# A change to a kernel

A Trainium2 kernel in Tile for eight cores. Each change is traced through the code before it is run; then its result is given, and at the end why.

## The inputs

From the reference program:

~~~python
D_MODEL = 2048
BATCH = 1
SEQ = 256
DEPTH = 1
N_META = 16
CHUNK = 64
MIX_WIDTH = D_MODEL
GLA_WIDTH = MIX_WIDTH // 2
POOL_WIDTH = MIX_WIDTH - GLA_WIDTH
GLA_HEADS = 4
GLA_DV = GLA_WIDTH // GLA_HEADS
GLA_DK = GLA_DV // 2
GLA_KW = GLA_HEADS * GLA_DK
GATE_RANK = 16
GATE_TAU = 16.0
POOL_WINDOWS = (2, 4, 8, 16)
POOL_GROUPS = len(POOL_WINDOWS)
POOL_GC = POOL_WIDTH // POOL_GROUPS
D_FF = 4 * D_MODEL
EPS = 1e-6
SPLIT_POINTS = (
    GLA_KW,
    2 * GLA_KW,
    2 * GLA_KW + GLA_WIDTH,
    2 * GLA_KW + 2 * GLA_WIDTH,
    2 * GLA_KW + 2 * GLA_WIDTH + GATE_RANK,
)
D_IN = 2 * GLA_KW + 2 * GLA_WIDTH + GATE_RANK + POOL_WIDTH
kernel_name = "hybrid_gla_multiscale_pool_meta"
_drawn_inputs = setup_float32
def setup_float32(seed: int = 0) -> dict:
    key = jax.random.key(0)
    ks = jax.random.split(key, 16)
    f32 = jnp.float32
    nrm = lambda k, shape, s: jax.random.normal(k, shape, f32) * s
    return {
        "x": nrm(ks[0], (BATCH, SEQ, D_MODEL), 1.0),
        "meta_tokens": nrm(ks[1], (N_META, D_MODEL), 1.0),
        "norm1_w": 1.0 + nrm(ks[2], (DEPTH, D_MODEL), 0.02),
        "w_in": nrm(ks[3], (DEPTH, D_MODEL, D_IN), D_MODEL ** -0.5),
        "gate_w2": nrm(ks[4], (DEPTH, GATE_RANK, GLA_KW), GATE_RANK ** -0.5),
        "gate_b": nrm(ks[5], (DEPTH, GLA_KW), 0.1),
        "gla_norm_w": 1.0 + nrm(ks[6], (DEPTH, GLA_DV), 0.02),
        "pool_w": nrm(ks[7], (DEPTH, POOL_GROUPS, POOL_GC, POOL_GC), POOL_GC ** -0.5),
        "pool_scale": 1.0 + nrm(ks[8], (DEPTH, POOL_WIDTH), 0.1),
        "w_out": nrm(ks[9], (DEPTH, MIX_WIDTH, D_MODEL), MIX_WIDTH ** -0.5),
        "norm2_w": 1.0 + nrm(ks[10], (DEPTH, D_MODEL), 0.02),
        "mlp_w1": nrm(ks[11], (DEPTH, D_MODEL, D_FF), D_MODEL ** -0.5),
        "mlp_w2": nrm(ks[12], (DEPTH, D_FF, D_MODEL), D_FF ** -0.5),
        "final_norm_w": 1.0 + nrm(ks[13], (D_MODEL,), 0.02),
    }
def setup_float32(seed=0):
    import zlib
    import numpy as np
    out = dict(_drawn_inputs(seed))
    spreads = {}
    factors = {'norm1_w': 3.012,
     'gate_b': 3.486,
     'gla_norm_w': 20.308,
     'norm2_w': 10.806,
     'final_norm_w': 21.343,
     'pool_scale': 3.202}
    for name, (base, spread) in spreads.items():
        noise = np.random.default_rng([zlib.crc32(name.encode()), seed]).standard_normal(out[name].shape)
        drawn = base * np.exp(spread * noise) if base else spread * noise
        out[name] = __import__('jax').numpy.asarray(drawn.astype(out[name].dtype))
    for name, factor in factors.items():
        out[name] = (out[name] * factor).astype(out[name].dtype)
    return out
def setup_inputs():
    return {k: jnp.asarray(v).astype(jnp.bfloat16) for k, v in setup_float32(0).items()}
~~~

## The kernel

This version passes the check below.

~~~python
import math
import ml_dtypes
import numpy as np
from concourse import mybir, bass
F32 = mybir.dt.float32
BF = mybir.dt.bfloat16
I32 = mybir.dt.int32
ALU = mybir.AluOpType
ACTF = mybir.ActivationFunctionType
AX = mybir.AxisListType
GROUPS = [list(range(8))]
EPS = 1e-6
D = 2048
KT = 16
def input_shard_spec():
    ax = ("core_a", "core_b", "hbm")
    head = ("core_a", "core_b")
    return {
        "gate_w2": (None, None, head),
        "gate_b": (None, head),
        "gla_norm_w": (None, "hbm"),
        "pool_w": (None, head, "hbm", None),
        "pool_scale": (None, head),
        "w_out": (None, None, ax),
        "norm2_w": (None, ax),
        "mlp_w1": (None, None, ax),
        "mlp_w2": (None, ax, None),
        "final_norm_w": (ax,),
    }
def _tables():
    ident = np.eye(128, dtype=np.float32)
    causal = (np.arange(128)[:, None] <= np.arange(128)[None, :]).astype(np.float32)
    sel8 = np.zeros((128, 16), np.float32)
    for p in range(128):
        sel8[p, p // 8] = 1.0
    common = np.concatenate([ident, causal, sel8], axis=1)
    per = np.zeros((8, 128, 258), np.float32)
    per16 = np.zeros((8, 16, 128), np.float32)
    for pid in range(8):
        w = (2, 4, 8, 16)[pid // 2]
        cur = np.zeros((128, 128), np.float32)
        prev = np.zeros((128, 128), np.float32)
        for t in range(128):
            for u in range(t - w + 1, t + 1):
                if u >= 0:
                    cur[u, t] += 1.0 / w
                else:
                    prev[128 + u, t] += 1.0 / w
            cur[t, t] -= 1.0
        per[pid, :, 0:128] = cur
        per[pid, :, 128:256] = prev
        per[pid, :, 256 + pid // 4] = 1.0
        per16[pid] = prev[112:128]
    return common.astype(ml_dtypes.bfloat16), per.astype(ml_dtypes.bfloat16), per16.astype(ml_dtypes.bfloat16)
def kernel(tc, ins, outs):
    nc = tc.nc
    x, meta, w_in = ins["x"], ins["meta_tokens"], ins["w_in"]
    out = outs[0]
    common_np, per_np, per16_np = _tables()
    c_tab = nc.inline_tensor(common_np, name="common_table")
    p_tab = nc.inline_tensor(per_np, name="core_table")
    p16_tab = nc.inline_tensor(per16_np, name="meta_table")
    from contextlib import ExitStack
    with ExitStack() as es:
        W = es.enter_context(tc.sbuf_pool(name="w", bufs=1))
        psT = es.enter_context(tc.psum_pool(name="psT", bufs=4))
        psA = es.enter_context(tc.psum_pool(name="psA", bufs=4))
        def sb(shape, dt, name, tag=None):
            return W.tile(shape, dt, name=name, tag=tag or name)
        def ptf(shape, name):
            return psT.tile(shape, F32, name=name, tag="T")
        def pt(shape, dt, name):
            return psT.tile(shape, dt, name=name, tag="T")
        def pa(shape, name):
            return psA.tile(shape, F32, name=name, tag="A")
        NB = 4
        C0 = 192
        NR = [144, 128]
        COL = [0, 144]
        poolG = [sb([128, 8, 256], BF, f"poolG{b}") for b in range(2)]
        glaG = [sb([128, 8, 130], BF, f"glaG{b}") for b in range(2)]
        hG = [sb([128, 8, 258], BF, f"hG{b}") for b in range(2)]
        rG = [[sb([128, 8, 64], BF, f"rG{b}_{j}") for j in range(NB)] for b in range(2)]
        fG = [[sb([128, 8, C0], BF, f"fGa{b}"), sb([128, 8, 260 - C0], BF, f"fGb{b}")] for b in range(2)]
        pP = [sb([128, 16, NR[b]], BF, f"pP{b}") for b in range(2)]
        rA = [sb([128, 8, NR[b]], BF, f"rA{b}") for b in range(2)]
        rB = [sb([128, 8, NR[b]], BF, f"rB{b}") for b in range(2)]
        shared = [t[:] for t in rA + rB + poolG + glaG + hG + rG[0] + rG[1] + fG[0] + fG[1]]
        cc = es.enter_context(tc.collective(replica_groups=GROUPS, shared_outs=shared, sems=22))
        es.enter_context(tc.manual_schedule())
        sems = list(cc.sems)
        def gather(dst, src):
            s = sems.pop()
            inc = cc.remote_dma_broadcast_einops(dst[:].bitcast(I32), src[:].bitcast(I32), remote_sem=s, repeat="R p f -> S p R f")
            cc.wait_inc(s, inc, acquire=[dst[:]])
        def a2a(dst, src):
            s = sems.pop()
            inc = cc.remote_dma_broadcast_einops(dst[:], src, remote_sem=s, rearrange="R p S c -> S p R c")
            cc.wait_inc(s, inc, acquire=[dst[:]])
        AHEAD = 3
        HOLD_AT = 5
        stream = []
        hold = {}
        def paced(out_, in_):
            d = nc.sync.dma_start(out=out_, in_=in_)
            if len(stream) in hold:
                tc.add_manual_dep(d.ins, hold[len(stream)].ins.name,
                                  mybir.DependencyInfo(mybir.DependencyClass.Sync, mybir.DependencyReason.DATA), reason="exchange first")
            if len(stream) >= AHEAD:
                tc.add_manual_dep(d.ins, stream[-AHEAD].ins.name,
                                  mybir.DependencyInfo(mybir.DependencyClass.Sync, mybir.DependencyReason.DATA), reason="pace")
            stream.append(d)
        ctab = sb([128, 272], BF, "ctab")
        xb = [sb([128, D], BF, f"x{b}") for b in range(2)]
        xm = sb([16, D], BF, "xm")
        xm8 = sb([128, 256], BF, "xm8")
        n1r = sb([16, 128], BF, "n1r")
        wg = sb([128, KT, 16], BF, "wg")
        win = sb([128, KT, 512], BF, "win")
        gw2 = sb([16, 128], BF, "gw2")
        gbr = sb([1, 128], BF, "gbr")
        vecs = sb([5, 128], BF, "vecs")
        ptab = sb([128, 258], BF, "ptab")
        tprev16 = sb([16, 128], BF, "ptab16")
        pw = sb([128, 256], BF, "pw")
        wv = w_in[0].rearrange("(k p) c -> p k c", p=128)
        nc.scalar.dma_start(out=ctab[:], in_=c_tab[:, :])
        nc.scalar.dma_start(out=n1r[:], in_=ins["norm1_w"][0, :].rearrange("(k p) -> k p", p=128))
        nc.scalar.dma_start(out=xm8[:], in_=meta[:, :].rearrange("r (c f) -> (r c) f", f=256))
        nc.scalar.preload_act_table_set("natural_log_exp_and_others")
        def load_x(b):
            for hf in range(2):
                nc.sync.dma_start(out=xb[b][:, hf * 1024:hf * 1024 + 1024], in_=x[0, b * 128:b * 128 + 128, hf * 1024:hf * 1024 + 1024])
        load_x(0)
        nc.sync.dma_start(out=xm[:], in_=meta[:, :])
        pid = nc.sync.partition_id()
        col = pid * 512 + (pid + 2) // 8 * 16
        def load_win(k0, k1):
            nc.sync.dma_start(out=win[:, k0:k1, :], in_=wv[:, k0:k1, bass.ds(col, 512)])
        load_win(0, 4)
        nc.sync.dma_start(out=wg[:], in_=wv[:, :, 3072:3088])
        load_win(4, 9)
        nc.sync.dma_start(out=gw2[:], in_=ins["gate_w2"][0, :, :])
        nc.sync.dma_start(out=gbr[:], in_=ins["gate_b"][:, :])
        load_win(9, 14)
        load_win(14, 16)
        nc.sync.dma_start(out=ptab[:], in_=p_tab[bass.ds(pid, 1), :, :].rearrange("a p c -> p (a c)"))
        nc.sync.dma_start(out=tprev16[:], in_=p16_tab[bass.ds(pid, 1), :, :].rearrange("a p c -> p (a c)"))
        nc.sync.dma_start(out=vecs[0:1, :], in_=ins["gla_norm_w"][:, :])
        nc.sync.dma_start(out=vecs[1:3, :], in_=ins["pool_scale"][0, :].rearrange("(a p) -> a p", p=128))
        nc.sync.dma_start(out=vecs[3:5, :], in_=ins["norm2_w"][0, :].rearrange("(a p) -> a p", p=128))
        load_x(1)
        nc.sync.dma_start(out=pw[:], in_=ins["pool_w"][0, 0, :, :])
        wo = sb([128, 16, 256], BF, "wo")
        wov = ins["w_out"][0].rearrange("(k p) c -> p k c", p=128)
        xr = sb([128, 2, 256], BF, "xr")
        fnw = sb([128, 256], BF, "fnw")
        fnws = sb([128, 256], F32, "fnws")
        w1 = [sb([128, KT, 256], BF, f"w1_{i}") for i in range(4)]
        w1v = ins["mlp_w1"][0].rearrange("(k p) c -> p k c", p=128)
        w2 = [sb([128, 2, D], BF, f"w2_{i}") for i in range(2)]
        w2v = ins["mlp_w2"][0].rearrange("(m p) c -> p m c", p=128)
        def load_w2(i, dst):
            for m in range(2):
                for c in range(0, D, 1024):
                    paced(dst[:, m, c:c + 1024], w2v[:, 2 * i + m, c:c + 1024])
        def load_weights():
            paced(xr[:], x[0].rearrange("(b p) c -> p b c", p=128)[:, :, bass.ds(pid * 256, 256)])
            for k in (8, 12, 0, 4):
                paced(wo[:, k:k + 4], wov[:, k:k + 4])
            for i in range(4):
                for k in range(0, KT, 4):
                    paced(w1[i][:, k:k + 4], w1v[:, k:k + 4, i * 256:(i + 1) * 256])
            for i in range(2):
                load_w2(i, w2[i])
        zero = sb([128, 256], BF, "zero")
        nc.vector.memset(zero[:], 0.0)
        def warm(n):
            ps = pt([128, 256], F32, "warm")
            for _ in range(n):
                nc.tensor.matmul(ps[:], zero[:, 0:128], zero[:], start=True, stop=True)
        onesf = sb([128, 128], F32, "onesf")
        nc.gpsimd.memset(onesf[:], 1.0)
        onesb = sb([128, 272], BF, "onesb")
        nc.gpsimd.memset(onesb[:], 1.0)
        epsb = {}
        for n_ in (256, D):
            epsb[n_] = sb([128, 1], F32, f"eps{n_}")
            nc.gpsimd.memset(epsb[n_][:], n_ * EPS)
        sT = [sb([128, 128], BF, f"sT{b}") for b in range(2)]
        for b in range(2):
            nc.gpsimd.memset(sT[b][:], 0.0)
        ident = ctab[:, 0:128]
        identf = sb([128, 128], F32, "identf")
        causal = sb([128, 128], I32, "causal")
        sel8 = sb([128, 16], F32, "sel8")
        nc.gpsimd.tensor_copy(sel8[:], ctab[:, 256:272])
        nc.gpsimd.tensor_copy(identf[:], ident)
        nc.gpsimd.tensor_copy(causal[:], ctab[:, 128:256])
        b80 = sb([128, 1], F32, "b80")
        nc.gpsimd.memset(b80[:], 80.0)
        tcur, tprev = ptab[:, 0:128], ptab[:, 128:256]
        flags = sb([128, 2], F32, "flags")
        mIb = [sb([128, 128], BF, f"mI{i}") for i in range(2)]
        mI = [t[:] for t in mIb]
        def half_selectors():
            nc.gpsimd.tensor_copy(flags[:], ptab[:, 256:258])
            for i in range(2):
                nc.gpsimd.tensor_scalar(out=mI[i], in0=ident, scalar1=flags[:, i:i + 1], scalar2=None, op0=ALU.mult)
        def vec_cols(src, n, name, scale=1.0):
            ps = pt([128, 16], BF, "psvec")
            nc.tensor.transpose(ps[:, 0:n], src[0:n, :], ident[0:n, 0:n])
            t = sb([128, n], F32, name)
            nc.vector.tensor_scalar(out=t[:], in0=ps[:, 0:n], scalar1=scale, scalar2=None, op0=ALU.mult)
            return t
        xT = sb([128, KT, 272], BF, "xT")
        junk = sb([128, D], BF, "junk")
        R = sb([128, 272], F32, "R")
        rm = sb([16, 1], F32, "rm")
        def rsq(dst, src, n):
            nc.scalar.activation(dst, src, ACTF.Ln, bias=epsb[n][0:dst.shape[0], :])
            nc.scalar.activation(dst, dst, ACTF.Exp, scale=-0.5)
        def trans_x(b, half):
            ps = pt([128, 8, 128], BF, "psx")
            for k8 in range(8):
                k = half * 8 + k8
                nc.tensor.transpose(ps[:, k8, :], xb[b][:, k * 128:(k + 1) * 128], ident)
            return ps
        def evac_x(b, half, ps, act=False, q=None):
            c0 = 16 + 128 * b
            if q is not None:
                k0 = 8 * half + 4 * q
                nc.vector.tensor_tensor(out=xT[:, k0:k0 + 4, c0:c0 + 128], in0=ps[:, 4 * q:4 * q + 4],
                                        in1=n1[:, k0:k0 + 4].unsqueeze(2).to_broadcast([128, 4, 128]), op=ALU.mult)
            elif act:
                for k8 in range(8):
                    nc.scalar.activation(xT[:, 8 * half + k8, c0:c0 + 128], ps[:, k8, :], ACTF.Copy, scale=n1[:, 8 * half + k8:8 * half + k8 + 1])
            else:
                nc.vector.tensor_tensor(out=xT[:, 8 * half:8 * half + 8, c0:c0 + 128], in0=ps[:],
                                        in1=n1[:, 8 * half:8 * half + 8].unsqueeze(2).to_broadcast([128, 8, 128]), op=ALU.mult)
        ss = sb([128, 2], F32, "ss")
        rs = sb([128, 2], F32, "rs")
        ssm = sb([128, 1], F32, "ssm")
        rstd = [rs[:, b:b + 1] for b in range(2)]
        def stats(b):
            nc.scalar.activation(junk[:], xb[b][:], ACTF.Square, accum_out=ss[:, b:b + 1])
        def stats_meta():
            nc.scalar.activation(junk[:, 0:256], xm8[:], ACTF.Square, accum_out=ssm[:])
            psz = pt([16, 1], F32, "psz")
            nc.tensor.matmul(psz[:], sel8[:], ssm[:], start=True, stop=True)
            return psz
        def make_R(b):
            ps = pt([128, 144], F32, "psR")
            if b == 0:
                nc.tensor.matmul(ps[:, 0:16], rm[:].to_broadcast([16, 128]), identf[0:16, 0:16], start=True, stop=True)
            nc.tensor.matmul(ps[:, 16:144], rstd[b].to_broadcast([128, 128]), identf[:], start=True, stop=True)
            lo = 16 * b
            nc.vector.tensor_copy(R[:, 16 + 128 * b - 16 + lo:144 + 128 * b], ps[:, lo:144])
        COL = [0, 144]
        def proj_mm(ps, b, blk, k0, k1):
            n, c0 = NR[b], COL[b]
            for k in range(k0, k1):
                nc.tensor.matmul(ps, win[:, k, blk * 128:blk * 128 + 128], xT[:, k, c0:c0 + n], start=(k == 0), stop=(k == KT - 1))
        def send_proj(b, pss):
            n = NR[b]
            pay = pP[b]
            dst = pay[:, 0:8, :].rearrange("p (i d) c -> p i d c", d=2)
            nb = 4 // len(pss)
            for t, ps in enumerate(pss):
                src = ps.unsqueeze(2).to_broadcast([128, nb, 2, n])
                if t % 2 == 0:
                    nc.scalar.copy(dst[:, t * nb:(t + 1) * nb], src)
                else:
                    nc.vector.tensor_copy(dst[:, t * nb:(t + 1) * nb], src)
            a2a(rA[b], pay[:, 0:8, :])
            two = pay[:].rearrange("p (h s two) c -> p h s two c", h=2, two=2)
            last = nc.vector.tensor_copy(two[:, 1, :, 0, :], two[:, 0, :, 0, :])
            a2a(rB[b], pay[:].rearrange("p (s two) c -> p s two c", two=2)[:, :, 0, :])
            return last
        nat_m = sb([16, 256], BF, "nat_m")
        nat = [sb([128, 256], BF, f"nat{b}") for b in range(2)]
        def natural_mm(b, meta_rows=False, pool=None):
            o = 0 if meta_rows else NR[b] - 128
            n = 16 if meta_rows else 128
            ps = (pool or pa)([n, 2, 128], "psn")
            for vi in range(2):
                for i in range(2):
                    nc.tensor.matmul(ps[:, vi, :], rB[b][:, 2 + 4 * vi + i, o:o + n], mI[i], start=(i == 0), stop=(i == 1))
            return ps[:].rearrange("p a c -> p (a c)")
        LNQS = -0.5 * math.log(128.0)
        EQ2 = sb([128, 256], F32, "EQ")
        EK2 = sb([128, 256], F32, "EK")
        EQ = [EQ2[:, 128 * b:128 * b + 128] for b in range(2)]
        EK = [EK2[:, 128 * b:128 * b + 128] for b in range(2)]
        sc = sb([128, 4], F32, "sc")
        bias = sb([128, 4], F32, "bias")
        Em = sb([128, 16], F32, "Em")
        gT = sb([16, 272], BF, "gT")
        glr_m = sb([16, 16], BF, "glr_m")
        glr = sb([128, 2, 16], BF, "glr")
        psgl = {}
        def gate_proj(g):
            n, c0 = (16, 0) if g == 0 else (128, 128 * g - 112)
            psgl[g] = pt([128, 16], F32, "psgl")
            for k in range(KT):
                nc.tensor.matmul(psgl[g][0:n, :], xT[:, k, c0:c0 + n], wg[:, k, :], start=(k == 0), stop=(k == KT - 1))
        def gate_in(b):
            if b == 0:
                nc.vector.tensor_scalar(out=glr_m[:], in0=psgl[0][0:16, :], scalar1=rm[:], scalar2=None, op0=ALU.mult)
            nc.vector.tensor_scalar(out=glr[:, b, :], in0=psgl[1 + b][:], scalar1=rstd[b], scalar2=None, op0=ALU.mult)
            ps = pt([16, 144], BF, "psgT")
            if b == 0:
                nc.tensor.transpose(ps[:, 0:16], glr_m[:], ident[0:16, 0:16])
            nc.tensor.transpose(ps[:, 16:144], glr[:, b, :], ident)
            lo = 16 * b
            nc.vector.tensor_copy(gT[:, COL[b]:COL[b] + NR[b]], ps[:, lo:144])
        ab = sb([128, 272], F32, "ab")
        mn = sb([128, 272], F32, "mn")
        G = sb([128, 272], F32, "G")
        E = sb([128, 2, 256], F32, "E")
        def gates(b):
            cs = slice(COL[b], COL[b] + NR[b])
            pg = pt([128, 144], F32, "pg")[:, 0:NR[b]]
            nc.tensor.matmul(pg, gw2[:], gT[:, cs], start=True, stop=False)
            nc.tensor.matmul(pg, gbr[:], onesb[0:1, 0:NR[b]], start=False, stop=True)
            nc.scalar.activation(ab[:, cs], pg, ACTF.Abs)
            nc.vector.tensor_scalar(out=mn[:, cs], in0=pg, scalar1=0.0, scalar2=None, op0=ALU.min)
            nc.scalar.activation(ab[:, cs], ab[:, cs], ACTF.Exp, scale=-1.0)
            nc.scalar.activation(ab[:, cs], ab[:, cs], ACTF.Ln, bias=1.0)
        def cumulate(b):
            cs = slice(COL[b], COL[b] + NR[b])
            nc.vector.tensor_tensor_scan(out=G[:, cs], data0=mn[:, cs], data1=ab[:, cs],
                                         initial=0.0 if b == 0 else G[:, 143:144], op0=ALU.add, op1=ALU.subtract)
        def decays(b):
            r0, r1, g0 = G[:, 79:80], G[:, 207:208], G[:, 15:16]
            r = (r0, r1)[b]
            nc.gpsimd.tensor_scalar(out=bias[:, 2 * b:2 * b + 1], in0=r, scalar1=1.0 / 16, scalar2=None, op0=ALU.mult)
            nc.gpsimd.tensor_scalar(out=bias[:, 2 * b + 1:2 * b + 2], in0=r, scalar1=-1.0 / 16, scalar2=LNQS, op0=ALU.mult, op1=ALU.add)
            if b == 0:
                nc.gpsimd.tensor_tensor(out=sc[:, 0:1], in0=r0, in1=g0, op=ALU.subtract)
                nc.gpsimd.tensor_scalar(out=Em[:], in0=G[:, 0:16], scalar1=g0, scalar2=None, op0=ALU.subtract)
            else:
                nc.gpsimd.tensor_tensor(out=sc[:, 1:2], in0=r1, in1=r0, op=ALU.subtract)
                nc.gpsimd.tensor_tensor(out=sc[:, 2:3], in0=r1, in1=g0, op=ALU.subtract)
        def expo(b):
            rows = slice(16 + 128 * b, 144 + 128 * b)
            es = slice(128 * b, 128 * b + 128)
            nc.scalar.activation(E[:, 1, es], G[:, rows], ACTF.Exp, scale=-1.0 / 16, bias=bias[:, 2 * b:2 * b + 1])
            nc.scalar.activation(E[:, 0, es], G[:, rows], ACTF.Exp, scale=1.0 / 16, bias=bias[:, 2 * b + 1:2 * b + 2])
            if b == 0:
                nc.scalar.activation(Em[:], Em[:], ACTF.Exp, scale=-1.0 / 16)
                nc.scalar.activation(sc[:, 0:1], sc[:, 0:1], ACTF.Exp, scale=1.0 / 16)
            else:
                nc.scalar.activation(sc[:, 1:3], sc[:, 1:3], ACTF.Exp, scale=1.0 / 16)
            nc.vector.tensor_tensor(out=EK[b], in0=E[:, 1, es], in1=R[:, rows], op=ALU.mult)
            nc.vector.tensor_tensor(out=EQ[b], in0=E[:, 0, es], in1=R[:, rows], op=ALU.mult)
            if b == 0:
                nc.gpsimd.tensor_tensor(out=Em[:], in0=Em[:], in1=R[:, 0:16], op=ALU.mult)
        ppay = [sb([128, 256], BF, f"ppay{b}") for b in range(2)]
        cv = [sb([128, 128], BF, f"cv{b}") for b in range(2)]
        def pool_conv(b):
            ps = pt([128, 128], F32, "psc")
            if b == 0:
                nc.tensor.matmul(ps[:], nat_m[:, 128:256], tprev16, start=True, stop=False)
            else:
                nc.tensor.matmul(ps[:], nat[0][:, 128:256], tprev, start=True, stop=False)
            nc.tensor.matmul(ps[:], nat[b][:, 128:256], tcur, start=False, stop=True)
            nc.vector.tensor_copy(cv[b][:], ps[:])
        def pool_mm(b):
            ps2 = [pa([128, 128], "psp") for _ in range(2)]
            for dh in range(2):
                nc.tensor.matmul(ps2[dh][:], pw[:, dh * 128:(dh + 1) * 128], cv[b][:], start=True, stop=True)
            return ps2
        gpay = [sb([128, 130], BF, f"gpay{b}") for b in range(2)]
        S0 = sb([128, 128], F32, "S0")
        ki = [sb([128, 128], BF, f"ki{b}") for b in range(2)]
        qd = [sb([128, 128], BF, f"qd{b}") for b in range(2)]
        Sb = [sb([128, 128], BF, f"Sb{b}") for b in range(2)]
        ke = sb([128, 16], BF, "ke")
        keT = sb([16, 128], BF, "keT")
        kn = sb([128, 128], BF, "kn")
        rr = [sb([128, 128], F32, f"rr{b}") for b in range(2)]
        er = [sb([128, 128], F32, f"er{b}") for b in range(2)]
        o2 = [sb([128, 128], BF, f"o2{b}") for b in range(2)]
        def keys(b):
            o = NR[b] - 128
            nc.vector.tensor_tensor(out=ki[b][:], in0=rA[b][:, 1, o:o + 128], in1=EK[b], op=ALU.mult)
            nc.vector.tensor_tensor(out=qd[b][:], in0=rA[b][:, 0, o:o + 128], in1=EQ[b], op=ALU.mult)
            if b == 0:
                nc.vector.tensor_tensor(out=ke[:], in0=rA[0][:, 1, 0:16], in1=Em[:], op=ALU.mult)
        def scores(b):
            pss = pt([128, 128], F32, "pss")
            nc.tensor.matmul(pss[:], ki[b][:], qd[b][:], start=True, stop=True)
            nc.vector.copy_predicated(sT[b][:], causal[:], pss[:])
        def meta_keys():
            ps = pt([16, 128], BF, "pske")
            nc.tensor.transpose(ps[:], ke[:], ident)
            nc.vector.tensor_copy(keT[:], ps[:])
        def meta_state():
            ps0 = pt([128, 128], F32, "ps0")
            nc.tensor.matmul(ps0[:], keT[:], nat_m[:, 0:128], start=True, stop=True)
            nc.vector.tensor_scalar(out=Sb[0][:], in0=ps0[:], scalar1=sc[:, 0:1], scalar2=None, op0=ALU.mult)
            return ps0
        def gla_o(b):
            pso = pa([128, 128], "pso")
            nc.tensor.matmul(pso[:], nat[b][:, 0:128], sT[b][:], start=True, stop=False)
            nc.tensor.matmul(pso[:], Sb[b][:], qd[b][:], start=False, stop=True)
            return pso
        def next_state(ps0):
            pskn = pt([128, 128], BF, "pskn")
            nc.tensor.transpose(pskn[:], ki[0][:], ident)
            nc.vector.tensor_copy(kn[:], pskn[:])
            nc.vector.tensor_scalar(out=S0[:], in0=ps0[:], scalar1=sc[:, 2:3], scalar2=None, op0=ALU.mult)
            psd = pt([128, 128], F32, "psd")
            nc.tensor.matmul(psd[:], kn[:], nat[0][:, 0:128], start=True, stop=True)
            nc.vector.scalar_tensor_tensor(out=Sb[1][:], in0=psd[:], scalar=sc[:, 1:2], in1=S0[:], op0=ALU.mult, op1=ALU.add)
        def r_mm(b, pool=None):
            o = NR[b] - 128
            psr = (pool or pa)([128, 128], "psr")
            for i in range(2):
                nc.tensor.matmul(psr[:], mI[i], rB[b][:, 4 + i, o:o + 128], start=(i == 0), stop=(i == 1))
            return psr
        def mix(b, fill):
            psr = r_mm(b, None if b == 0 else ptf)
            psm_ = natural_mm(0, True) if b == 0 else None
            psn = natural_mm(b, pool=None if b == 0 else ptf)
            nc.vector.tensor_tensor(out=rr[b][:], in0=psr[:], in1=R[:, 16 + 128 * b:144 + 128 * b], op=ALU.mult)
            nc.scalar.activation(nat[b][:], psn, ACTF.Copy, scale=rstd[b])
            nc.scalar.activation(er[b][:], rr[b][:], ACTF.Relu, bias=b80[:])
            nc.scalar.activation(er[b][:], er[b][:], ACTF.Exp, scale=-1.0, bias=b80[:])
            nc.scalar.activation(er[b][:], er[b][:], ACTF.Ln, bias=1.0)
            nc.scalar.activation(er[b][:], er[b][:], ACTF.Exp, scale=-1.0)
            if b == 0:
                nc.vector.tensor_scalar(out=nat_m[:], in0=psm_, scalar1=rm[:], scalar2=None, op0=ALU.mult)
            fill(0)
            ps0 = meta_state() if b == 0 else None
            pool_conv(b)
            pso = gla_o(b)
            fill(1)
            ps2 = pool_mm(b)
            nc.vector.tensor_scalar(out=ppay[b][:, 0:128], in0=ps2[0][:], scalar1=vc[:, 1:2], scalar2=None, op0=ALU.mult)
            nc.scalar.activation(ppay[b][:, 128:256], ps2[1][:], ACTF.Copy, scale=vc[:, 2:3])
            gather(poolG[b], ppay[b])
            nc.scalar.activation(o2[b][:], pso[:], ACTF.Square)
            nc.vector.scalar_tensor_tensor(out=rr[b][:], in0=rr[b][:], scalar=glaw[:], in1=er[b][:], op0=ALU.mult, op1=ALU.mult)
            fill(2)
            pq = pt([128, 1], F32, "pq")
            nc.tensor.matmul(pq[:], o2[b][:], onesb[:, 0:1], start=True, stop=True)
            nc.vector.tensor_tensor(out=gpay[b][:, 0:128], in0=pso[:], in1=rr[b][:], op=ALU.mult)
            last = nc.vector.tensor_copy(gpay[b][:, 128:130].bitcast(F32), pq[:])
            gather(glaG[b], gpay[b])
            return ps0, last
        hres = [sb([128, 256], F32, f"hres{b}") for b in range(2)]
        hpay = [sb([128, 258], BF, f"hpay{b}") for b in range(2)]
        ysb = sb([128, 2, 4, 256], BF, "ysum")
        hb = [sb([128, 256], BF, f"hb{b}") for b in range(2)]
        jk = [sb([128, 256], BF, f"jk{b}") for b in range(2)]
        ha = [sb([128, 256], F32, f"ha{b}") for b in range(2)]
        rh = [sb([128, 4], F32, f"rh{b}") for b in range(2)]
        def pool_sum(b):
            pv = poolG[b][:].rearrange("p (g j) c -> p g j c", j=2)
            for g2 in range(2):
                gs = slice(2 * g2, 2 * g2 + 2)
                nc.vector.tensor_tensor(out=ysb[:, b, gs], in0=pv[:, gs, 0, :], in1=pv[:, gs, 1, :], op=ALU.add)
        def wout_pool(b):
            psp = pt([128, 256], F32, "psp2")
            for i in range(8):
                g, dh = i // 2, i % 2
                nc.tensor.matmul(psp[:], ysb[:, b, g, dh * 128:(dh + 1) * 128], wo[:, 8 + i, :], start=(i == 0), stop=(i == 7))
            nc.vector.tensor_tensor(out=hres[b][:], in0=psp[:], in1=xr[:, b, :], op=ALU.add)
        def head_rstd(b):
            ssg = glaG[b][:, :, 128:130].bitcast(F32).rearrange("p (h j) c -> p h (j c)", j=2)
            nc.vector.tensor_tensor(out=rh[b][:], in0=ssg[:, :, 0], in1=ssg[:, :, 1], op=ALU.add)
            rsq(rh[b][:], rh[b][:], 256)
        def wout_gla(b):
            h = hres[b]
            ph = []
            for hd in range(4):
                ph.append((pa if hd < 2 or b == 0 else ptf)([128, 256], "ph"))
                for j in range(2):
                    r = hd * 2 + j
                    nc.tensor.matmul(ph[hd][:], glaG[b][:, r, 0:128], wo[:, r, :], start=(j == 0), stop=(j == 1))
            nc.scalar.activation(ha[b][:], ph[1][:], ACTF.Copy, scale=rh[b][:, 1:2])
            nc.vector.scalar_tensor_tensor(out=h[:], in0=ph[0][:], scalar=rh[b][:, 0:1], in1=h[:], op0=ALU.mult, op1=ALU.add)
            nc.vector.scalar_tensor_tensor(out=ha[b][:], in0=ph[2][:], scalar=rh[b][:, 2:3], in1=ha[b][:], op0=ALU.mult, op1=ALU.add)
            nc.vector.scalar_tensor_tensor(out=h[:], in0=ph[3][:], scalar=rh[b][:, 3:4], in1=h[:], op0=ALU.mult, op1=ALU.add)
            nc.vector.tensor_tensor(out=hb[b][:], in0=h[:], in1=ha[b][:], op=ALU.add)
        def send_h(b):
            h = hres[b]
            ps = [pt([128, 128], BF, "pth") for _ in range(2)]
            for ct in range(2):
                nc.tensor.transpose(ps[ct][:], hb[b][:, ct * 128:(ct + 1) * 128], ident)
            nc.vector.tensor_scalar(out=hpay[b][:, 0:128], in0=ps[0][:], scalar1=vc[:, 3:4], scalar2=None, op0=ALU.mult)
            nc.vector.tensor_scalar(out=hpay[b][:, 128:256], in0=ps[1][:], scalar1=vc[:, 4:5], scalar2=None, op0=ALU.mult)
            gather(hG[b], hpay[b])
            nc.vector.tensor_tensor(out=h[:], in0=h[:], in1=ha[b][:], op=ALU.add)
        aTb = sb([128, 2, 8, 128], BF, "aT")
        aT = [aTb[:, b] for b in range(2)]
        r2 = [sb([128, 1], F32, f"r2_{b}") for b in range(2)]
        def mlp_scale(b):
            if True:
                nc.vector.tensor_reduce(out=r2[b][:], in_=hG[b][:, :, 256:258].bitcast(F32).rearrange("p r c -> p (r c)"), axis=AX.X, op=ALU.add)
                nc.vector.tensor_scalar(out=r2[b][:], in0=r2[b][:], scalar1=1.0 / D, scalar2=EPS, op0=ALU.mult, op1=ALU.add)
                nc.vector.reciprocal(r2[b][:], r2[b][:])
        def mlp1(b, mps, pool=None):
            for mp in mps:
                ps = (pool or pa)([128, 2, 128], "psu")
                for m2 in range(2):
                    for k in range(KT):
                        r, ct = k // 2, k % 2
                        nc.tensor.matmul(ps[:, m2, :], w1[mp][:, k, m2 * 128:(m2 + 1) * 128],
                                         hG[b][:, r, ct * 128:(ct + 1) * 128], start=(k == 0), stop=(k == KT - 1))
                up = sb([128, 2, 128], BF, f"up{b}_{mp}", tag=f"up{mp % 2}")
                nc.scalar.activation(up[:], ps[:], ACTF.Relu)
                nc.vector.tensor_tensor(out=aT[b][:, 2 * mp:2 * mp + 2, :], in0=up[:], in1=ps[:], op=ALU.mult)
        def w2r(m, j):
            return w2[m // 2][:, m % 2, :].rearrange("p (s j c) -> p s j c", s=8, j=NB)[:, :, j, :]
        def send_y(b, j, ps):
            pay = sb([128, 8, 64], BF, f"mp{b}_{j}")
            if j % 2 == 0:
                nc.scalar.activation(pay[:], ps[:], ACTF.Copy, scale=r2[b][:])
            else:
                nc.vector.tensor_scalar(out=pay[:], in0=ps[:], scalar1=r2[b][:], scalar2=None, op0=ALU.mult)
            a2a(rG[b][j], pay[:])
        pm = []
        def mlp2_stream(b, m0, m1):
            if m0 == 0:
                pm.extend(pa([128, 8, 64], "psm2") for _ in range(NB))
            for m in range(m0, m1):
                for j in range(NB):
                    nc.tensor.matmul(pm[j][:], aT[b][:, m, :], w2r(m, j), start=(m == 0), stop=(m == 7))
        def mlp2_piece(b, j):
            ps = pt([128, 8, 64], F32, "psm3")
            for m in range(8):
                nc.tensor.matmul(ps[:], aT[b][:, m, :], w2r(m, j), start=(m == 0), stop=(m == 7))
            send_y(b, j, ps)
        y = [sb([128, 256], F32, f"y{b}") for b in range(2)]
        fpay = [[sb([128, C0], BF, f"fpa{b}"), sb([128, 260 - C0], BF, f"fpb{b}")] for b in range(2)]
        psy = {}
        ysum0 = sb([128, 256], F32, "ysum0")
        def sum_piece(b, j):
            if b == 0:
                nc.vector.tensor_reduce(out=ysum0[:, j * 64:(j + 1) * 64], in_=rG[b][j][:].rearrange("p r c -> p c r"), axis=AX.X, op=ALU.add)
                psy[0] = ysum0
                return
            if j == 0:
                psy[b] = pa([128, 256], "psy")
            for r in range(8):
                nc.tensor.matmul(psy[b][:, j * 64:(j + 1) * 64], ident, rG[b][j][:, r, :], start=(r == 0), stop=(r == 7))
        def send_f(b, part):
            c0, c1 = (0, C0) if part == 0 else (C0, 256)
            n = c1 - c0
            jk = sb([128, n], BF, f"jf{b}_{part}")
            nc.vector.tensor_tensor(out=y[b][:, c0:c1], in0=psy[b][:, c0:c1], in1=hres[b][:, c0:c1], op=ALU.add)
            nc.scalar.activation(jk[:], y[b][:, c0:c1], ACTF.Square,
                                 accum_out=fpay[b][1][:, 256 - C0 + 2 * part:256 - C0 + 2 * part + 2].bitcast(F32))
            nc.vector.tensor_tensor(out=fpay[b][part][:, 0:n], in0=y[b][:, c0:c1], in1=fnws[:, c0:c1], op=ALU.mult)
            gather(fG[b][part], fpay[b][part])
        def final(b):
            r3 = sb([128, 1], F32, f"r3_{b}")
            nc.vector.tensor_reduce(out=r3[:], in_=fG[b][1][:, :, 256 - C0:260 - C0].bitcast(F32), axis=AX.XY, op=ALU.add)
            rsq(r3[:], r3[:], D)
            ot = sb([128, 8, 256], BF, f"ot{b}", tag=f"x{b}")
            for half in range(2):
                r0, r1 = half * 4, half * 4 + 4
                nc.vector.tensor_scalar(out=ot[:, r0:r1, 0:C0], in0=fG[b][0][:, r0:r1, :], scalar1=r3[:], scalar2=None, op0=ALU.mult)
                nc.scalar.activation(ot[:, r0:r1, C0:256], fG[b][1][:, r0:r1, 0:256 - C0], ACTF.Copy, scale=r3[:])
                nc.sync.dma_start(out=out[0, b * 128:(b + 1) * 128, half * 1024:(half + 1) * 1024].rearrange("p (r c) -> p r c", c=256), in_=ot[:, r0:r1, :])
        warm(11)
        t0 = trans_x(0, 0)
        n1 = vec_cols(n1r, 16, "n1", D ** 0.5)
        t1 = trans_x(0, 1)
        psm = pt([128, KT, 16], BF, "psm")
        for k in range(KT):
            nc.tensor.transpose(psm[:, k, :], xm[:, k * 128:(k + 1) * 128], ident[0:16, 0:16])
        evac_x(0, 0, t0)
        nc.vector.tensor_tensor(out=xT[:, :, 0:16], in0=psm[:], in1=n1[:].unsqueeze(2).to_broadcast([128, KT, 16]), op=ALU.mult)
        evac_x(0, 1, t1)
        stats(0)
        psz = stats_meta()
        rsq(rm[:], psz[:], D)
        rsq(rs[:, 0:1], ss[:, 0:1], D)
        pp0 = [pa([128, 1, 144], "pst")[:] for _ in range(4)]
        def proj0(k0, k1):
            for k in range(k0, k1):
                for blk in range(4):
                    proj_mm(pp0[blk][:, 0], 0, blk, k, k + 1)
        def proj1(blk, k0=0, k1=KT):
            proj_mm(pp1[blk // 2][:, blk % 2], 1, blk, k0, k1)
        warm(2)
        proj0(0, 4)
        gate_proj(0)
        gate_proj(1)
        warm(3)
        gate_in(0)
        make_R(0)
        gates(0)
        cumulate(0)
        proj0(4, 9)
        decays(0)
        proj0(9, 16)
        expo(0)
        half_selectors()
        vc = vec_cols(vecs, 5, "vc")
        glaw = sb([128, 1], F32, "glaw")
        nc.vector.tensor_scalar(out=glaw[:], in0=vc[:, 0:1], scalar1=16.0, scalar2=None, op0=ALU.mult)
        hold[0] = send_proj(0, pp0)
        t2 = trans_x(1, 0)
        t3 = trans_x(1, 1)
        evac_x(1, 0, t2, act=True)
        evac_x(1, 1, t3, q=0)
        pp1 = [pt([128, 2, 128], F32, "pst")[:] for _ in range(2)]
        keys(0)
        evac_x(1, 1, t3, q=1)
        proj1(0, 0, 8)
        scores(0)
        meta_keys()
        def fill0(i):
            (lambda: proj1(0, 8, 16), lambda: proj1(1, 0, 8), lambda: proj1(1, 8, 16))[i]()
        ps0, last = mix(0, fill0)
        hold[HOLD_AT] = last
        load_weights()
        proj1(2)
        proj1(3)
        stats(1)
        rsq(rs[:, 1:2], ss[:, 1:2], D)
        gate_proj(2)
        gate_in(1)
        make_R(1)
        gates(1)
        send_proj(1, pp1)
        cumulate(1)
        decays(1)
        w2b = sb([128, 4, D], BF, "w2b", tag="win")
        for i in range(2):
            w2.append(w2b[:, 2 * i:2 * i + 2])
            load_w2(2 + i, w2[2 + i])
        paced(fnw[:], ins["final_norm_w"][:].partition_broadcast(128))
        warm(4)
        pool_sum(0)
        wout_pool(0)
        head_rstd(0)
        expo(1)
        wout_gla(0)
        nc.scalar.activation(jk[0][:], hb[0][:], ACTF.Square, accum_out=hpay[0][:, 256:258].bitcast(F32))
        next_state(ps0)
        warm(3)
        send_h(0)
        keys(1)
        scores(1)
        mix(1, lambda i: warm(2))
        warm(4)
        mlp_scale(0)
        mlp1(0, [0])
        pool_sum(1)
        mlp1(0, [1])
        wout_pool(1)
        head_rstd(1)
        wout_gla(1)
        nc.scalar.activation(jk[1][:], hb[1][:], ACTF.Square, accum_out=hpay[1][:, 256:258].bitcast(F32))
        mlp1(0, [2])
        send_h(1)
        mlp1(0, [3])
        mlp2_stream(0, 0, 2)
        mlp_scale(1)
        mlp1(1, [0, 1, 2, 3], ptf)
        nc.vector.tensor_scalar(out=fnws[:], in0=fnw[:], scalar1=D ** 0.5, scalar2=None, op0=ALU.mult)
        mlp2_stream(0, 2, 8)
        for j in range(NB):
            send_y(0, j, pm[j])
        mlp2_piece(1, 0)
        for j in range(4):
            sum_piece(0, j)
        send_f(0, 0)
        send_f(0, 1)
        mlp2_piece(1, 1)
        sum_piece(1, 0)
        final(0)
        mlp2_piece(1, 2)
        sum_piece(1, 1)
        mlp2_piece(1, 3)
        sum_piece(1, 2)
        send_f(1, 0)
        sum_piece(1, 3)
        send_f(1, 1)
        final(1)
~~~

## The check

Each version is built for the chip and then run in the instruction-level simulator with its race detector on. The run must end, and the outputs must be finite and agree with the reference within bounds. A version can fail by a data race, a semaphore race, a deadlock, NaN or inf, wrong values, a read of memory that it has not written, or a refusal by the build. The simulator fills memory that was never written with NaN and refuses most reads of bytes that still belong to an earlier tile. Tile gives a tile its slot at its first write; tiles of one tag take their slots in the order in which the code first writes them, while other ready work may be reordered; a deadlock over slots is found when the kernel is built. The race detector takes semaphore waits and drains, with what follows from them, as order. Queue order serves between TensorE's matmuls and transposes, except in the row-tile case below; on another engine it does not order a compute instruction's write after an earlier compute instruction's read, whatever the distance. It also counts as data races, when nothing orders them, two engines on one PSUM bank and 32-partition quadrant, reads included; two matmuls from different row tiles of one tiling mode into one bank and quadrant; and two Pool instructions in which different Q7 cores both read or both write the same 16 partitions, the cores being counted from each operand's start partition. A wait on an engine's compute instruction covers its earlier compute instructions. Most reads of SBUF or PSUM bytes last written under another tensor's name are refused, padding included.

## Change 1, to the kernel above

~~~diff
--- before.py
+++ after.py
@@ -125,14 +125,12 @@
         pw = sb([128, 256], BF, "pw")
         wv = w_in[0].rearrange("(k p) c -> p k c", p=128)
         nc.scalar.dma_start(out=ctab[:], in_=c_tab[:, :])
-        nc.scalar.dma_start(out=n1r[:], in_=ins["norm1_w"][0, :].rearrange("(k p) -> k p", p=128))
-        nc.scalar.dma_start(out=xm8[:], in_=meta[:, :].rearrange("r (c f) -> (r c) f", f=256))
+        nc.sync.dma_start(out=xb[0][:, 0:1024], in_=x[0, 0:128, 0:1024])
+        nc.scalar.dma_start(out=xb[0][:, 1024:2048], in_=x[0, 0:128, 1024:2048])
         nc.scalar.preload_act_table_set("natural_log_exp_and_others")
-        def load_x(b):
-            for hf in range(2):
-                nc.sync.dma_start(out=xb[b][:, hf * 1024:hf * 1024 + 1024], in_=x[0, b * 128:b * 128 + 128, hf * 1024:hf * 1024 + 1024])
-        load_x(0)
-        nc.sync.dma_start(out=xm[:], in_=meta[:, :])
+        nc.gpsimd.dma_start(out=n1r[:], in_=ins["norm1_w"][0, :].rearrange("(k p) -> k p", p=128))
+        nc.gpsimd.dma_start(out=xm[:], in_=meta[:, :])
+        nc.gpsimd.dma_start(out=xm8[:], in_=meta[:, :].rearrange("r (c f) -> (r c) f", f=256))
         pid = nc.sync.partition_id()
         col = pid * 512 + (pid + 2) // 8 * 16
         def load_win(k0, k1):
@@ -149,7 +147,8 @@
         nc.sync.dma_start(out=vecs[0:1, :], in_=ins["gla_norm_w"][:, :])
         nc.sync.dma_start(out=vecs[1:3, :], in_=ins["pool_scale"][0, :].rearrange("(a p) -> a p", p=128))
         nc.sync.dma_start(out=vecs[3:5, :], in_=ins["norm2_w"][0, :].rearrange("(a p) -> a p", p=128))
-        load_x(1)
+        for hf in range(2):
+            nc.sync.dma_start(out=xb[1][:, hf * 1024:hf * 1024 + 1024], in_=x[0, 128:256, hf * 1024:hf * 1024 + 1024])
         nc.sync.dma_start(out=pw[:], in_=ins["pool_w"][0, 0, :, :])
         wo = sb([128, 16, 256], BF, "wo")
         wov = ins["w_out"][0].rearrange("(k p) c -> p k c", p=128)
@@ -242,8 +241,13 @@
         rs = sb([128, 2], F32, "rs")
         ssm = sb([128, 1], F32, "ssm")
         rstd = [rs[:, b:b + 1] for b in range(2)]
+        ssh = sb([128, 2], F32, "ssh")
         def stats(b):
-            nc.scalar.activation(junk[:], xb[b][:], ACTF.Square, accum_out=ss[:, b:b + 1])
+            if b == 0:
+                nc.scalar.activation(junk[:], xb[b][:], ACTF.Square, accum_out=ss[:, b:b + 1])
+            else:
+                for hf in range(2):
+                    nc.scalar.activation(junk[:, hf * 1024:hf * 1024 + 1024], xb[b][:, hf * 1024:hf * 1024 + 1024], ACTF.Square, accum_out=ssh[:, hf:hf + 1])
         def stats_meta():
             nc.scalar.activation(junk[:, 0:256], xm8[:], ACTF.Square, accum_out=ssm[:])
             psz = pt([16, 1], F32, "psz")
@@ -420,10 +424,10 @@
             for i in range(2):
                 nc.tensor.matmul(psr[:], mI[i], rB[b][:, 4 + i, o:o + 128], start=(i == 0), stop=(i == 1))
             return psr
-        def mix(b, fill):
+        def mix(b, fill, mid=lambda: None):
             psr = r_mm(b, None if b == 0 else ptf)
+            psn = natural_mm(b, pool=None if b == 0 else ptf)
             psm_ = natural_mm(0, True) if b == 0 else None
-            psn = natural_mm(b, pool=None if b == 0 else ptf)
             nc.vector.tensor_tensor(out=rr[b][:], in0=psr[:], in1=R[:, 16 + 128 * b:144 + 128 * b], op=ALU.mult)
             nc.scalar.activation(nat[b][:], psn, ACTF.Copy, scale=rstd[b])
             nc.scalar.activation(er[b][:], rr[b][:], ACTF.Relu, bias=b80[:])
@@ -437,6 +441,7 @@
             pool_conv(b)
             pso = gla_o(b)
             fill(1)
+            mid()
             ps2 = pool_mm(b)
             nc.vector.tensor_scalar(out=ppay[b][:, 0:128], in0=ps2[0][:], scalar1=vc[:, 1:2], scalar2=None, op0=ALU.mult)
             nc.scalar.activation(ppay[b][:, 128:256], ps2[1][:], ACTF.Copy, scale=vc[:, 2:3])
@@ -577,8 +582,6 @@
         nc.vector.tensor_tensor(out=xT[:, :, 0:16], in0=psm[:], in1=n1[:].unsqueeze(2).to_broadcast([128, KT, 16]), op=ALU.mult)
         evac_x(0, 1, t1)
         stats(0)
-        psz = stats_meta()
-        rsq(rm[:], psz[:], D)
         rsq(rs[:, 0:1], ss[:, 0:1], D)
         pp0 = [pa([128, 1, 144], "pst")[:] for _ in range(4)]
         def proj0(k0, k1):
@@ -589,63 +592,75 @@
             proj_mm(pp1[blk // 2][:, blk % 2], 1, blk, k0, k1)
         warm(2)
         proj0(0, 4)
+        psz = stats_meta()
+        rsq(rm[:], psz[:], D)
         gate_proj(0)
         gate_proj(1)
-        warm(3)
         gate_in(0)
+        proj0(4, 5)
         make_R(0)
         gates(0)
         cumulate(0)
-        proj0(4, 9)
+        proj0(5, 9)
         decays(0)
         proj0(9, 16)
         expo(0)
         half_selectors()
-        vc = vec_cols(vecs, 5, "vc")
-        glaw = sb([128, 1], F32, "glaw")
-        nc.vector.tensor_scalar(out=glaw[:], in0=vc[:, 0:1], scalar1=16.0, scalar2=None, op0=ALU.mult)
         hold[0] = send_proj(0, pp0)
         t2 = trans_x(1, 0)
         t3 = trans_x(1, 1)
-        evac_x(1, 0, t2, act=True)
+        stats(1)
+        evac_x(1, 0, t2)
+        pp1 = [pt([128, 2, 128], F32, "pst")[:] for _ in range(2)]
+        warm(3)
+        keys(0)
         evac_x(1, 1, t3, q=0)
-        pp1 = [pt([128, 2, 128], F32, "pst")[:] for _ in range(2)]
-        keys(0)
-        evac_x(1, 1, t3, q=1)
         proj1(0, 0, 8)
         scores(0)
         meta_keys()
+        vc = vec_cols(vecs, 5, "vc")
         def fill0(i):
-            (lambda: proj1(0, 8, 16), lambda: proj1(1, 0, 8), lambda: proj1(1, 8, 16))[i]()
-        ps0, last = mix(0, fill0)
+            if i == 0:
+                proj1(2, 0, 8)
+            elif i == 1:
+                proj1(0, 8, 12)
+                proj1(2, 8, 12)
+            else:
+                proj1(0, 12, 16)
+        def mid0():
+            evac_x(1, 1, t3, q=1)
+        glaw = sb([128, 1], F32, "glaw")
+        nc.vector.tensor_scalar(out=glaw[:], in0=vc[:, 0:1], scalar1=16.0, scalar2=None, op0=ALU.mult)
+        ps0, last = mix(0, fill0, mid0)
         hold[HOLD_AT] = last
         load_weights()
-        proj1(2)
-        proj1(3)
-        stats(1)
+        nc.vector.tensor_tensor(out=ss[:, 1:2], in0=ssh[:, 0:1], in1=ssh[:, 1:2], op=ALU.add)
         rsq(rs[:, 1:2], ss[:, 1:2], D)
         gate_proj(2)
+        proj1(1, 0, 8)
         gate_in(1)
+        proj1(1, 8, 16)
         make_R(1)
         gates(1)
-        send_proj(1, pp1)
+        proj1(2, 12, 16)
+        proj1(3)
         cumulate(1)
         decays(1)
+        send_proj(1, pp1)
+        expo(1)
         w2b = sb([128, 4, D], BF, "w2b", tag="win")
         for i in range(2):
             w2.append(w2b[:, 2 * i:2 * i + 2])
             load_w2(2 + i, w2[2 + i])
         paced(fnw[:], ins["final_norm_w"][:].partition_broadcast(128))
-        warm(4)
+        warm(2)
         pool_sum(0)
         wout_pool(0)
         head_rstd(0)
-        expo(1)
         wout_gla(0)
         nc.scalar.activation(jk[0][:], hb[0][:], ACTF.Square, accum_out=hpay[0][:, 256:258].bitcast(F32))
+        send_h(0)
         next_state(ps0)
-        warm(3)
-        send_h(0)
         keys(1)
         scores(1)
         mix(1, lambda i: warm(2))
~~~

### Trace

1. Hunks in order.
   - Loads: `xb[0]` halves go on sync and scalar; `n1r`, `xm`, `xm8` go on gpsimd; `xb[1]` is inlined on sync.
   - `ssh` [128,2] F32 is new, and `stats(1)` becomes two half sums.
   - `mix` gains `mid`, and `psn` is now made before `psm_` (psA tag "A").
   - `stats_meta` and `rsq(rm)` move after `proj0(0, 4)`. `warm(3)` goes and `proj0(4, 5)` is inserted.
   - `vc` and `glaw` move later. `stats(1)` moves early, and `evac_x(1, 0, t2)` goes to VectorE.
   - `evac_x(1, 1, t3, q=1)` moves into `mid0`. `fill0` now runs blocks 0 and 2, with block 1 later.
   - `send_proj(1)` follows `decays(1)`, and `expo(1)` follows it. `send_h(0)` precedes `next_state(ps0)`.

2. Loads. Are all bytes written before use? `xb[0][:, 0:1024]` and `[1024:2048]` cover D = 2048. `xb[1]` gets hf = 0 and 1 with rows 128:256. `xm` [16, 2048], `n1r` [16,128] and `xm8` [128,256] keep their source patterns. Plain copies with equal dtypes are legal from the Pool queue. Tile's semaphores order each reader behind its DMA, so issuing from three engines needs no queue order.

3. Statistics. For hf = 0, `accum_out=ssh[:, 0:1]`; for hf = 1, `ssh[:, 1:2]`. The add into `ss[:, 1:2]` precedes `rsq(rs[:, 1:2], ss[:, 1:2], D)`. Both halves of `junk` are scratch. `rm` is written before `gate_in(0)` and `make_R(0)`, its first readers. `stats_meta` needs `sel8` and `ssm`, both written. The values are unchanged.

4. Accumulation in `pp1`. Blocks 0 and 1 share bank `pp1[0]`; blocks 2 and 3 share `pp1[1]`. Could one start clear the other's bits mid-group?
   - Bank `pp1[0]`: block 0 runs k 0..7, 8..11 and 12..15 (stop), then block 1 runs 0..7 and 8..15.
   - Bank `pp1[1]`: block 2 runs 0..7, 8..11 and 12..15, then block 3 runs 0..15.

   The Trainium skill's PSUM page says `first_mm` clears the bits of the whole bank but not its data. Each start here finds the other group of its bank complete or not yet begun, so the sums stand.

5. `xT` columns for b = 1. `evac_x(1, 0, t2)` writes k 0..7, `q=0` writes k 8..11 and `q=1` writes k 12..15. `fill0(0)` reads 0..7, `fill0(1)` reads 8..11, and `fill0(2)` reads 12..15 after `mid()`. Every read has its writer earlier in the code.

6. Slots of tag "A". `pp0` holds four until `send_proj(0)` has copied them. `mix(0)` then takes `psr`, `psn`, `psm_`, `pso`, which is four. The two `psp` tiles reuse the slots of `psr` and `psn`, whose readers (`rr`, `nat`) come earlier. The swap of `psn` and `psm_` changes nothing here.

7. Slots of tag "T", `bufs=4`, around `mix(0)`, in order of first write:
   - `t2` and `t3` are written. `evac_x(1, 0, t2)` frees `t2`. `warm` has no reader and frees.
   - `proj1(0, 0, 8)` writes `pp1[0]`. Held: `t3`, `pp1[0]`.
   - `pss`, `pske` and `psvec` each come and go through the remaining slots, their readers being the predicated copy, `keT` and `vc`.
   - `fill(0)` is `proj1(2, 0, 8)`, the first write of `pp1[1]`. Held: `t3`, `pp1[0]`, `pp1[1]`.
   - `meta_state()` writes `ps0`. It is returned and read again in `next_state(ps0)` by `nc.vector.tensor_scalar(out=S0[:], in0=ps0[:], ...)`. Held: four.
   - `pool_conv(0)` makes `psc` with `pt([128, 128], F32, "psc")`. This is a fifth tile.

8. Who can free a slot for `psc`?
   - `pp1[0]` and `pp1[1]` are read only by `send_proj(1, pp1)`, much later, after matmuls that follow in TensorE's queue.
   - `ps0` ends in `next_state`, later still, and it needs `nat[0]` and `ki[0]`.
   - `t3` ends at `evac_x(1, 1, t3, q=1)`, which runs from `mid()`. That line stands after `pool_conv(b)`, `gla_o(b)` and `fill(1)`.

   Before the change `q=1` stood ahead of `proj1(0, 0, 8)`, and `pp1[1]` was first written by `proj1(2)` after the whole of `mix(0)`. During `pool_conv(0)` only `pp1[0]` and `ps0` were held, so `psc` had room. Both facts change together here.

9. Does the evacuation get past the block? On VectorE, `pool_conv` issues `nc.vector.tensor_copy(cv[b][:], ps[:])` before the `q=1` multiply. The copy needs the `psc` matmuls, which need a slot, which needs the `q=1` multiply, which stands behind the copy in VectorE's in-order queue. In program order this is a cycle. The multiply's own inputs, `t3` and `n1`, are ready, so a scheduler free to move it ahead of the copy would escape. The kernel enters `tc.manual_schedule()`, whose body is not printed; its name and the hand-placed fillers point to the written order being kept. The earlier code never needed such a move: its tightest point is `ps0`, two `pp1` tiles and `psgl`, four in all, with the reader of `psgl` issued before `psgT` is first written.

10. Later places.
    - `gate_proj(2)` holds `ps0`, two `pp1` and `psgl`. `psgl` is read before `psgT` is written, and `psR` and `pg` follow singly, so this fits.
    - `send_h(0)` takes two `pth` beside `ps0` after `pp1` is freed, which fits.
    - `expo(1)` has `R`, `bias` and `sc[:, 1:3]` ready.
    - `w2b` on tag "win" is written after `proj1(3)`, the last reader of `win`.
    - `vc` and `glaw` are made before `mix(0)` uses them.

11. Weighing. Arithmetic, bank groups and operands hold. The one fault is the fifth live tile of tag "T" at `pool_conv(0)`, with its release placed behind an instruction that depends on it. In the written order it is certain and is met at build time. Only free reordering of VectorE work would avoid it. The forecast is a deadlock over slots, with a pass as the alternative.

Verdict before the run: it deadlocks (chance of passing: 32 in 100).

### Result

The version deadlocked.

~~~text
concourse.bass_interp.DeadlockException: Deadlock detected!
Tile psc_563 (needed by I-564, InstMatmult from kernel.py::368) is waiting for a slot of tag 'T' of pool 'psT' (bufs=4); all of that tag's slots are held by ps0_560, pst_502, pst_503, psx_490.
If the tiles on a line above must be live at the same time, raise bufs= for their tag or give some of them another tag.
Core 0, ins I-565, InstMatmult from kernel.py::371 deadlocked waiting for instruction I-564, InstMatmult from kernel.py::368 to start in instruction I-565
Core 0, ins I-566, InstTensorCopy from kernel.py::372 deadlocked waiting for instruction I-565, InstMatmult from kernel.py::371 to complete in instruction I-566
Core 0, ins I-568, InstMatmult from kernel.py::410 deadlocked waiting for instruction I-565, InstMatmult from kernel.py::371 to start in instruction I-568
Core 0, ins I-569, InstMatmult from kernel.py::411 deadlocked waiting for instruction I-568, InstMatmult from kernel.py::410 to start in instruction I-569
Core 0, ins I-570, InstMatmult from kernel.py::267 deadlocked waiting for instruction I-569, InstMatmult from kernel.py::411 to start in instruction I-570
Core 0, ins I-571, InstMatmult from kernel.py::267 deadlocked waiting for instruction I-570, InstMatmult from kernel.py::267 to start in instruction I-571
Core 0, ins I-572, InstMatmult from kernel.py::267 deadlocked waiting for instruction I-571, InstMatmult from kernel.py::267 to start in instruction I-572
Core 0, ins I-575, InstMatmult from kernel.py::267 deadlocked waiting for instruction I-574, InstMatmult from kernels/tile
~~~

## Trying a fix

Steps 7 to 9 found this fault. `psc_563`, wanted by I-564, is their fifth tile; `ps0_560` is `ps0`, `pst_502` and `pst_503` are the two `pp1` tiles, and `psx_490` is `t3`. I-566 is the copy into `cv[0]`. The message is cut after I-575.

~~~diff
--- before.py
+++ after.py
@@ -439,8 +439,8 @@
             fill(0)
             ps0 = meta_state() if b == 0 else None
+            mid()
             pool_conv(b)
             pso = gla_o(b)
             fill(1)
-            mid()
             ps2 = pool_mm(b)
             nc.vector.tensor_scalar(out=ppay[b][:, 0:128], in0=ps2[0][:], scalar1=vc[:, 1:2], scalar2=None, op0=ALU.mult)
~~~

The last read of `t3` now stands ahead of the copy into `cv[0]` in VectorE's queue and needs nothing from `psc`, so `psc` gets its slot. The count peaks at four: `ps0`, two `pp1` tiles and one of `psc`, `pq` or `psgl`. `fill(2)` still reads `xT` after its writer. The risk is a second fault hidden in the reordered gates or exchanges; the counts recounted there fit, so a pass is likely. Chance of passing: 88 in 100.

The patched version passed the check.

The run confirms that an earlier `mid()` removes the slot deadlock and that no second fault shows in the check; the patched version was not run on a chip. The patch cures the fault. It gives up the `q=1` evacuation's place after `pool_conv(0)`, `gla_o(0)` and `fill(1)`: on VectorE it now precedes the `cv[0]` copy. The forecast's list of fourth tiles omits `t3`, held at `meta_state()`, and `psgT`, `psR` and `pg`, which follow `psgl` one at a time beside `ps0` and the two `pp1` tiles; the peak is four all the same.

## Why change 1 failed

The deciding rule: a tag with `bufs=4` has four slots, and, as the stated check says, a tile takes one at its first write. Before the change, `q=1` stood ahead of `mix(0)` and the second `pp1` tile was first written after it, so `pool_conv(0)` found slots free. The change put `q=1` after `pool_conv(0)` and that first write before it, and the result shows that nothing moved the `q=1` multiply past the `cv` copy.

On a chip. The build stops while the instructions are being ordered, so no program exists and nothing reaches a chip.

On a chip. The build stops while the instructions are being ordered, so no program exists and nothing reaches a chip.

The trace in hindsight. The forecast was right. Steps 7 and 8 decided it, and step 9 closes the cycle; these hold when recounted.

Step 9 left one doubt, whether VectorE work might be moved ahead, because the body of `tc.manual_schedule()` is not printed. The result settles it for this build: the multiply was not moved ahead. That doubt is the only ground the trace gives for its 32 in 100 chance of passing. It named no second fault, and the patched version's pass shows none in the check.

To carry over. When a change delays the last use of a pool's tile or brings forward the first write of another tile of its tag, recount the live tiles of that tag at every first write between the old place and the new. Then check whether the use that would free a slot depends on, or is queued behind, an instruction that waits for that slot, itself or through others.
